# A change to a kernel

A Trainium2 kernel in raw Bass. Each change is traced through the code before it is run; then its result is given, and at the end why.

## The inputs

From the reference program:

~~~python
D_MODEL = 2048
BATCH = 1
SEQ = 256
DEPTH = 2
CHUNK = 64
N_META = 16
Q_BLOCK = 128
N_MIXERS = 2
RMS_EPS = 1e-6
DA_HEADS = 8
DA_HEAD_DIM = D_MODEL // (2 * DA_HEADS)
DA_V_DIM = 2 * DA_HEAD_DIM
ROPE_THETA = 500000.0
ROPE_DIM = DA_HEAD_DIM // 4
POOL_WINDOWS = (2, 4, 8, 16)
POOL_GROUPS = len(POOL_WINDOWS)
POOL_GROUP_DIM = D_MODEL // POOL_GROUPS
N_ATTN_LAYERS = (DEPTH + 1) // 2
N_POOL_LAYERS = DEPTH // 2
DEPTH_2 = 1
PLE_DIM = 256
NORM_EPS = 1e-6
RW_HEADS = 16
RW_HEAD_DIM = 64
RW_WIDTH = RW_HEADS * RW_HEAD_DIM
RW_DECAY_LORA = 64
RW_A_LORA = 64
RW_GATE_LORA = 160
RW_GN_EPS = 64e-5
RW_COLS = 3 * RW_WIDTH + RW_DECAY_LORA + RW_A_LORA + RW_GATE_LORA
RW_SPLITS = (RW_WIDTH, 2 * RW_WIDTH, 3 * RW_WIDTH, 3 * RW_WIDTH + RW_DECAY_LORA, 3 * RW_WIDTH + RW_DECAY_LORA + RW_A_LORA)
MLA_HEADS = 8
MLA_Q_RANK = 512
MLA_KV_RANK = 512
MLA_NOPE = 128
MLA_ROPE = 64
MLA_V = 128
MLA_COLS = MLA_Q_RANK + MLA_KV_RANK + MLA_ROPE
ROPE_BASE = 10000.0
D_FF = 5632
def setup_inputs(seed=0):
    out = dict(first_inputs(seed))
    for name, value in second_inputs(seed + 1).items():
        if name != "x":
            out[name + "_2"] = value
    return out
def setup_inputs(seed=0):
    import zlib
    import numpy as np
    out = dict(_drawn_inputs(seed))
    spreads = {}
    factors = {'pre_mix_norm_2': 2.904,
     'rw_w2_2': 8.0,
     'rw_k_k_2': 7.636,
     'rw_lnx_w_2': 35.959,
     'rw_lnx_b_2': 36.711,
     'mla_q_norm_2': 8.0,
     'mla_kv_norm_2': 8.0,
     'post_mix_norm_2': 5.35,
     'pre_ffn_norm_2': 4.68,
     'conv_b_2': 4.758,
     'post_ffn_norm_2': 22.845,
     'ple_norm_2': 30.396}
    for name, (base, spread) in spreads.items():
        noise = np.random.default_rng([zlib.crc32(name.encode()), seed]).standard_normal(out[name].shape)
        drawn = base * np.exp(spread * noise) if base else spread * noise
        out[name] = __import__('jax').numpy.asarray(drawn.astype(out[name].dtype))
    for name, factor in factors.items():
        out[name] = (out[name] * factor).astype(out[name].dtype)
    return out
~~~

## The kernel

This version passes the check below. Parts that the changes do not touch are left out, as marked.

~~~python
from contextlib import ExitStack
import math
import numpy as np
import concourse.bass as bass
from concourse import mybir
F32 = mybir.dt.float32
F32R = mybir.dt.float32r
I32 = mybir.dt.int32
ALU = mybir.AluOpType
ACT = mybir.ActivationFunctionType
AX = mybir.AxisListType
P = 128
D = 2048
META = 16
SEQ = 256
# ... lines 16 to 18 left out
SLOT_N = 512
# ... lines 20 to 27 left out
RW_N = 64
# ... lines 29 to 32 left out
MLA_SCALE = 192 ** -0.5
# ... lines 34 to 46 left out
    ("lnx_w", 8), ("lnx_b", 8), ("q_norm", 4), ("kv_norm", 4), ("post_mix", 16), ("pre_ffn", 16),
    ("conv_w", 3 * 88), ("conv_b", 88), ("post_ffn", 16), ("inv_freq", 1), ("rope_sign", 1),
]
PARAM, N_PARAMS = {}, 0
for _name, _count in PARAMS_OF:
    PARAM[_name] = N_PARAMS
    N_PARAMS += _count
# ... lines 54 to 60 stand in the diff
        at[name] = (n, n + count)
        n += count
    return at, n
def stage_consts():
    def fill(table, parts):
        at, n = columns(table)
        out = np.zeros((P, n), np.float32)
        for name, (a, b) in at.items():
            out[:, a:b] = parts[name]
        return out
    p = np.arange(P)
    head = (p[:, None] // 64 == p[None, :] // 64).astype(np.float32)
    base = fill(CONSTS_OF, {"ident": np.eye(P), "ones": np.ones((P, P)), "head_ones": head})
    inv = np.float32(500000.0) ** (-np.arange(0, 32, 2, dtype=np.float32) / np.float32(32))
    ang = (np.arange(ROWS, dtype=np.float32)[:, None] * inv[None, :]).astype(np.float32)
    ang = ang[:, p % 16].T
    sign = np.where(p % 32 < 16, -1.0, 1.0)[:, None]
    first = fill(CONSTS_FIRST, {"rope_cos": np.cos(ang), "rope_sin": np.sin(ang) * sign})
    i, t = (p % 64)[:, None], np.arange(64)[None, :]
    parts = {"before": i < t, "upto": i <= t, "after": i > t, "eye": i == t}
# ... lines 81 to 87 stand in the diff
def at(value, i, step):
    return value if i is None else i * step + value
class Steps:
    def __init__(self, engine, sem):
        self.engine, self.sem, self.n, self.turn, self.per = engine, sem, 0, None, 0
    def did(self, instruction):
        instruction.then_inc(self.sem, 1)
        self.n += 1
        self.settle()
# ... lines 97 to 99 left out
        self.turn, self.per, self.start = turn, per, self.n
    def leave(self, turns):
        assert self.n - self.start == self.per, f"a turn has {self.n - self.start} steps"
        self.n = self.start + self.per * turns
        self.turn = None
class Chip:
    def __init__(self, nc, ctx):
# ... lines 107 to 115 left out
        self.consts = self.sb(ctx, "consts", [P, columns(CONSTS_OF)[1]])
        self.small = self.sb(ctx, "small", [P, 64])
        self.ps = ctx.enter_context(nc.psum_tensor("banks", [P, 8, 512], F32))
# ... lines 119 to 121 left out
    def sem(self, name):
        if name not in self.names:
            self.names[name] = self.ctx.enter_context(self.nc.semaphore(name))
        return self.names[name]
    def const(self, name):
        a, b = columns(CONSTS_OF)[0][name]
        return self.consts[:, a:b]
    def param(self, name, k, rows=P):
        return self.params[0:rows, PARAM[name] + k:PARAM[name] + k + 1]
def wide(table, n):
    return table.unsqueeze(1).to_broadcast([P, n, table.shape[1]])
# ... lines 133 to 147 left out
def products(c, pe, n, x, tiles, outs, cols, first, last, i=None, step=0, ready=None, each=False, before=None, halves=(0, 1), used=True, single=None):
# ... lines 149 to 224 left out
def sum_squares(c, pe, acc, bank, cols, ready, value, done):
    pe.wait_ge(ready, value)
    n = cols.stop - cols.start
    for j in range(4):
        m = pe.matmul(c.ps[:, bank, 0:n], c.const("ones"), acc[:, j, cols], start=j == 0, stop=j == 3)
    m.then_inc(done, 1)
def root(c, act, bank, out, cols, ready, value, done, width=D, eps="eps", at=0):
    act.wait_ge(ready, value)
    act.activation(out[:, cols], c.ps[:, bank, at:at + cols.stop - cols.start], ACT.Sqrt,
                   bias=c.eps[eps], scale=1.0 / width).then_inc(done, 1)
# ... lines 235 to 254 left out
def begin_act(c, act, cols, g_pre):
# ... lines 256 to 263 left out
    act.copy(c.small[:, 4:5], c.eps["eps"])
# ... lines 265 to 282 left out
def boundary_dve(c, dve, st, t, b, norm, cols, g_pre, between, gained=None):
    dve.wait_ge(c.sem("root_done"), norm + 1)
    st.did(dve.reciprocal(t["rs"][:, cols], t["sd"][:, cols]))
# ... lines 286 to 367 left out
def h_sums_pe(c, pe, cols, squares):
    pe.wait_ge(c.sem("squares_ready"), squares)
    for bank, a, part in spare(cols):
        m = pe.matmul(c.ps[:, bank, a:a + part.stop - part.start], c.const("ones"), c.y[:, 0, part], start=True, stop=True)
    m.then_inc(c.sem("stats_done"), 1)
def pre_root_act(c, act, t, norm, cols):
    act.wait_ge(c.sem("stats_done"), norm + 1)
    for bank, a, part in spare(cols):
        m = act.activation(t["sd"][:, part], c.ps[:, bank, a:a + part.stop - part.start], ACT.Sqrt, bias=c.eps["eps"], scale=1.0 / D)
    m.then_inc(c.sem("root_done"), 1)
def pre_root_dve(c, dve, st, t, norm, cols):
    dve.wait_ge(c.sem("root_done"), norm + 1)
    st.did(dve.reciprocal(t["rs"][:, cols], t["sd"][:, cols]))
# ... lines 381 to 394 left out
def y_sums_begin_pe(c, pe, t, base, cols, bank, a):
    pe.wait_ge(c.sem("y_added"), Y_ADDED * (base // 4) + (3 if base == 12 else 4))
    for j in range(2 if base == 12 else 1):
        pe.matmul(c.ps[:, bank, a:a + cols.stop - cols.start], c.const("ones"), t["acc"][:, j, cols], start=j == 0, stop=False)
def y_sums_end_pe(c, pe, t, base, cols, bank, a):
    for j in range(4):
        pe.wait_ge(c.sem("y_squared"), Y_SQUARED * (base // 4) + 3 + j + 1)
        m = pe.matmul(c.ps[:, bank, a:a + cols.stop - cols.start], c.const("ones"), t["sq"][:, j, cols], start=False, stop=j == 3)
# ... lines 403 to 420 left out
def gained(c, act, chunk, j, cols, g_post, src):
    k = 4 * chunk + j
    return act.activation(c.y[:, k, cols], src, ACT.Copy, scale=c.param(g_post, k))
def sqrt_table(c, act):
    act.activation(c.small[:, 5:6], c.small[:, 4:5], ACT.Sqrt)
def y_take_act(c, act, chunk, done, cols, base, t, g_post):
    n, half = cols.stop - cols.start, 4 * (chunk % 2)
    bank = lambda j: c.ps[:, half + j, 0:n]
    if chunk == 2:
        act.wait_ge(c.sem("y_added"), Y_ADDED * (base // 4) + 1)
    if chunk < 3:
        act.wait_ge(c.sem("slot_used"), done)
        act.activation((t["sq"] if chunk else t["acc"])[:, :, cols], c.ps[:, half:half + 4, 0:n], ACT.Square).then_inc(c.sem("y_squared"), 1)
# ... lines 434 to 439 left out
    for j in range(4):
# ... lines 441 to 444 left out
        act.activation(t["sq"][:, j, cols], bank(j), ACT.Square).then_inc(c.sem("y_squared"), 1)
# ... lines 446 to 450 left out
def y_add_dve(c, dve, chunk, cols, base, t):
# ... lines 452 to 455 left out
    dve.tensor_tensor(t["acc"][:, :, cols], t["acc"][:, :, cols], t["sq"][:, :, cols], ALU.add).then_inc(c.sem("y_added"), 1)
# ... lines 457 to 477 left out
SCALE = 128 ** -0.5
# ... lines 479 to 493 left out
    sp.dma_start(t["first"][:], a["consts_first"]).then_inc(c.sem("consts_in"), 16)
    slot(3)
def attn_pe(c, t, pe):
    ps, S = c.ps, c.sem
# ... lines 498 to 515 left out
    def begin_sums():
        pe.wait_ge(S("consts_in"), 32)
        pe.wait_ge(S("squares_ready"), 1)
        for j in range(2):
            m = pe.matmul(ps[:, 7, 0:ROWS], c.const("ones"), c.y[:, j, :], start=j == 0, stop=j == 1)
        m.then_inc(S("stats_done"), 1)
        pe.wait_ge(S("lam_steps"), 1)
        pe.matmul(ps[:, 4, 0:2], c.const("ones"), t["lam"][:, 0:2], start=True, stop=True).then_inc(S("lam_steps"), 1)
    def head(h, i, proj, cur, old):
# ... lines 525 to 564 left out
        if old:
# ... lines 566 to 569 left out
            for j in range(tiles):
                m = pe.matmul(ps[:, 5 if cur else 7, 0:ROWS], c.const("ones"), t["osq"][:, j, :], start=j == 0, stop=j == tiles - 1)
# ... lines 572 to 579 left out
        if cur:
# ... lines 581 to 583 left out
            idt = c.const("ident")
# ... lines 585 to 604 left out
def attn_act(c, t, act):
    ps, S = c.ps, c.sem
    begin_act(c, act, slice(0, ROWS), "pre0")
    def head(h, i, proj, cur, old):
# ... lines 609 to 616 left out
        if h == 0:
            root(c, act, 7, t["sd"], slice(0, ROWS), S("stats_done"), 1, S("root_done"))
# ... lines 619 to 622 left out
        if cur:
# ... lines 624 to 629 left out
            for comp in range(2):
                if comp and proj:
                    sp(6)
                for q, a, b, keys in BLOCKS:
                    s = SCORES_AT[q]
                    m = act.activation(t["p"][a:b, comp, q, 0:keys], ps[a:b, 4 + comp, s:s + keys], ACT.Exp,
                                       bias=t["st"][a:b, 6 + 3 * comp + q:7 + 3 * comp + q], scale=SCALE,
# ... lines 637 to 649 left out
        if old:
            w("osum_done", h - 1)
            act.activation(t["so"][:], ps[:, 5 if cur else 7, 0:ROWS], ACT.Sqrt, bias=c.eps["eps"],
# ... lines 653 to 676 left out
    S = c.sem
# ... lines 678 to 683 left out
def attn_dve(c, t, dve, st):
    ps, S = c.ps, c.sem
# ... lines 686 to 693 left out
    first, _ = columns(CONSTS_FIRST)
    cos = t["first"][0:32, first["rope_cos"][0]:first["rope_cos"][1]]
    sin = t["first"][0:32, first["rope_sin"][0]:first["rope_sin"][1]]
    wide32 = lambda x, n: x.unsqueeze(1).to_broadcast([32, n, ROWS])
# ... lines 698 to 706 left out
    def head(h, i, proj, cur, old):
# ... lines 708 to 710 left out
        if proj:
# ... lines 712 to 715 left out
            if h == 0:
                dve.wait_ge(S("root_done"), 1)
                st.did(dve.reciprocal(t["rs"][:], t["sd"][:]))
# ... lines 719 to 734 left out
                m = dve.tensor_reduce(t["st"][a:b, q:q + 4:3], ps[a:b, 4:6, s:s + keys], AX.X, ALU.max)
            st.did(m)
            dve.tensor_scalar(t["st"][:, 6:12], t["st"][:, 0:6], -SCALE, None, ALU.mult).then_inc(S("negmax_ready"), 1)
# ... lines 738 to 748 left out
        if cur:
# ... lines 750 to 754 left out
            st.did(dve.reciprocal(t["st"][:, 18:24], t["st"][:, 12:18]))
            st.did(dve.tensor_scalar(t["st"][:, 21:24], t["st"][:, 21:24], t["lam"][:, 4:5], None, ALU.mult))
# ... lines 757 to 783 left out
        if old:
            w("oroot_done", h - 1)
            st.did(dve.reciprocal(t["ro"][:], t["so"][:]))
# ... lines 787 to 810 left out
    S = c.sem
# ... lines 812 to 840 left out
POOL_FROM = [ROWS - SEQ - width for width in POOL_WINDOWS]
def mid_act(c, t, act):
    S = c.sem
# ... lines 844 to 846 left out
    root(c, act, 0, t["sd"], R, S("stats_done"), 2, S("root_done"))
# ... lines 848 to 874 left out
    root(c, act, 0, t["sd"], BOTH, S("stats_done"), 4, S("root_done"))
    split_hi(c, act, n0 + 18)
    boundary_act(c, act, 2, BOTH, "pre_mix", {1: lambda: split_hi(c, act, FIRST_SLOT["rw_down"] + 3)})
def mid_pool(c, t, pool, st, a):
    S = c.sem
    R = slice(0, ROWS)
    for g, width in enumerate(POOL_WINDOWS):
# ... lines 882 to 885 left out
        src, flip, f = u, 0, POOL_FROM[g]
        for n in range(g + 1):
            s, dst = 2 ** n, t["sums"][flip]
            pool.tensor_copy(dst[:, :, f:f + s], src[:, :, f:f + s])
            st.did(pool.tensor_tensor(dst[:, :, f + s:], src[:, :, f + s:], src[:, :, f:ROWS - s], ALU.add))
            src, flip = dst, 1 - flip
        if g:
            pool.wait_ge(S("mixed_ready"), g)
        st.did(pool.tensor_scalar(t["mixed"][:, :, BOTH], src[:, :, BOTH], 1.0 / width, None, ALU.mult))
# ... lines 895 to 897 left out
    S, ps = c.sem, c.ps
# ... lines 899 to 948 left out
CHUNKS = SEQ // RW_N
# ... lines 950 to 952 left out
def angles_begin_dve(c, t, dve, st):
    parts = (6.28125, 2029 * 2.0 ** -20, 2 * math.pi - 6.28125 - 2029 * 2.0 ** -20)
# ... lines 955 to 960 left out
    for part in parts:
        st.did(dve.scalar_tensor_tensor(out=x[:], in0=turns[:], scalar=-part, in1=x[:], op0=ALU.mult, op1=ALU.add))
# ... lines 963 to 967 left out
    st.did(dve.scalar_tensor_tensor(out=x[:], in0=x[:], scalar=math.pi / 2, in1=t["turn"][:], op0=ALU.add, op1=ALU.subtract))
    dve.tensor_scalar(x[:], x[:], pi, -pi, ALU.min, ALU.max).then_inc(c.sem("angles_ready"), 1)
def shifted(c, dve, st, t, half, tiles, mu, mu_at, out, taken, split=None, behind=None):
# ... lines 971 to 980 left out
        lo_part(c, dve, behind, 0)
    for j in range(tiles):
        m = dve.scalar_tensor_tensor(out=out[:, j, :], in0=out[:, j, :], scalar=c.param(mu, mu_at + j),
                                     in1=z[:, j, 1:257], op0=ALU.mult, op1=ALU.add)
    m.then_inc(c.sem(taken + "_out"), 1)
    dve.wait_ge(c.sem(taken + "_out"), turn)
def mask_of(t, name):
    a, b = columns(CONSTS_RW)[0][name]
# ... lines 989 to 1002 stand in the diff
    ps, S = c.ps, c.sem
    first_two_pe(c, pe, FIRST_SLOT["rw_down"], c.xa, 2, BOTH, 3, [(banks(c, 0, SEQ)[:3], BOTH), (banks(c, 1, SEQ), BOTH)])
    t4 = lambda s: [(k, 4 * s + k) for k in range(4)]
    ones = c.const("head_ones")
    at_, cuts = [slice(0, 64), slice(64, 128)], [slice(64 * x, 64 * x + 64) for x in range(CHUNKS)]
    def head_sums(src, bank, done):
        for j in range(4):
            m = pe.matmul(ps[:, bank + j // 2, 256 * (j % 2):256 * (j % 2) + 256], ones, src[:, j, :], start=True, stop=True)
        m.then_inc(S(done), 1)
    for b in range(2):
# ... lines 1013 to 1015 left out
        for s in range(4 if b else 0):
            products(c, pe, n + s, c.xa, t4(s), banks(c, 1, SEQ), BOTH, s == 0, s == 3)
            if s == 0:
                pe.wait_ge(S("centred_squared"), 1)
                norm_sums(c, pe, t, t["sq"], "vars_done")
            if s == 2:
                norm_back(c, pe, t, t["sq"], 2)
        def small(slot, parts):
# ... lines 1024 to 1026 left out
            for j in range(4):
                a = slice(j * P, j * P + P)
                for w, y, z in ((w_hi, x_hi, 0), (w_hi, x_lo, 1), (w_lo, x_hi, 2)):
                    for bank, k, x, rows, first, last in parts:
                        out = ps[:, bank + j // 2, 256 * (j % 2):256 * (j % 2) + 256]
                        m = pe.matmul(out, w[rows, k, a], y[rows, x, :], start=first and z == 0, stop=last and z == 2)
# ... lines 1033 to 1037 left out
        for s in range(4):
            if s == 1:
# ... lines 1040 to 1043 left out
                norm_sums(c, pe, t, t["bon"], "kk_summed")
# ... lines 1045 to 1047 left out
            if s == 3:
                norm_back(c, pe, t, t["bon"], 2 * b + 1)
        small(n + 9, [(0, 1, 1, slice(0, P), True, False), (0, 2, 2, slice(0, P), False, True)])
        pe.wait_ge(S("rw_taken"), 3 * b + 2)
        for s in range(4):
            products(c, pe, n + 10 + s, c.xa, t4(s), banks(c, 1, SEQ), BOTH, s == 0, s == 3)
            if s == 2:
                pe.wait_ge(S("bonus_in"), b + 1)
                head_sums(t["bon"], 2, "bonus_summed")
# ... lines 1057 to 1059 left out
        def grams(src, base):
            for j in range(4):
                for x in range(CHUNKS):
                    for p in range(2):
                        u = unit(j, x // 2, p)
                        m = pe.matmul(ps[at_[x % 2], base + u // 4, 128 * (u % 4):128 * (u % 4) + 128],
                                      src[at_[p], j, cuts[x]], t["ar"][at_[p], j, x, :], start=True, stop=True)
# ... lines 1067 to 1083 left out
        for level in range(1, 6):
            v = 2 * (5 * b + level - 1)
            pe.wait_ge(S("masked_ready"), 5 * b + level)
            if level == 1:
                pe.wait_ge(S("grams_taken"), 3 * b + 2)
            for g in range(2):
                if level > 1:
# ... lines 1091 to 1097 left out
            if level == 1:
                pe.wait_ge(S("grams_taken"), 3 * b + 3)
            for g in range(2):
                pe.wait_ge(S("t_ready"), v + g + 1)
                for u in range(8 * g, 8 * g + 8):
                    for q in range(2):
                        cut = slice(64 * (u % 8), 64 * (u % 8) + 64)
                        if level < 5:
# ... lines 1106 to 1110 left out
        for src, base in ((t["bt"], 0), (t["kt"], 2), (t["v"], 4)):
            for j in range(4):
                for cc in range(2):
                    out = ps[:, base + j // 2, 128 * (2 * (j % 2) + cc):128 * (2 * (j % 2) + cc) + 128]
                    part = src[:, j, 128 * cc:128 * cc + 128]
                    if base == 4:
                        m = pe.matmul(out, part, mask_of(t, "centre"), start=True, stop=True)
                    else:
                        m = pe.transpose(out, part, c.const("ident"))
# ... lines 1120 to 1130 left out
        for x in range(CHUNKS):
            q, cc, v = x % 2, x // 2, CHUNKS * b + x
            own = [(p, j, unit(j, cc, p), 4 * p + j, slice(64 * j, 64 * j + 64)) for j in range(4) for p in range(2)]
            if x:
                pe.wait_ge(S("state_ready"), 3 * b + x)
                for p, j, u, u8, cut in own:
                    m = pe.matmul(ps[at_[q], 4 + p, cut], t["ar"][at_[p], j, x, 0:64], t["state"][at_[p], j, :], start=True, stop=True)
# ... lines 1138 to 1141 left out
                for p, j, u, u8, cut in own:
                    m = pe.matmul(ps[at_[p], 2, cut], t["state"][at_[p], j, :], t["ar"][at_[p], j, x, 64:128], start=True, stop=True)
# ... lines 1144 to 1146 left out
            for p, j, u, u8, cut in own:
                rhs = t["pb"][at_[q], u8, :] if x else t["la"][at_[q], u, :]
# ... lines 1149 to 1152 left out
            if x < CHUNKS - 1:
                for pair in range(0, 8, 2):
                    for p, j, u, u8, cut in own[pair:pair + 2]:
                        pe.matmul(ps[at_[p], 1, cut], t["nb"][at_[q], u, :], t["sa"][at_[q], u8, :], start=True, stop=False)
# ... lines 1157 to 1159 left out
            for pair in range(0, 8, 2):
                for p, j, u, u8, cut in own[pair:pair + 2]:
                    pe.matmul(ps[at_[p], 3, cut], t["sa"][at_[q], u8, :], t["mr"][at_[q], u, :], start=True, stop=False)
# ... lines 1163 to 1165 left out
def rw_act(c, t, act):
    ps, S = c.ps, c.sem
# ... lines 1168 to 1171 left out
    first = FIRST_SLOT["rw_half0"]
# ... lines 1173 to 1182 left out
    for b in range(2):
# ... lines 1184 to 1190 left out
        for bank, out, name in ((0, t["w"], "w0"), (2, t["a"], "a0")):
            for j in range(4):
                m = act.activation(out[:, j, :], ps[:, bank + j // 2, 256 * (j % 2):256 * (j % 2) + 256], ACT.Sigmoid,
                                   bias=c.param(name, 4 * b + j))
        m.then_inc(S("wa_taken"), 1)
        act.wait_ge(S("rw_taken_out"), 3 * b + 1)
        if b:
            act.wait_ge(S("rw_out"), 1)
        for j in range(4):
            act.activation(t["bon"][:, j, :], t["k"][:, j, :], ACT.Square, scale=c.param("k_k", 4 * b + j))
        for j in range(4):
            m = act.activation(t["kk"][:, j, :], t["k"][:, j, :], ACT.Copy, scale=c.param("k_k", 4 * b + j))
# ... lines 1203 to 1209 stand in the diff
        act.activation(t["w"][:], t["w"][:], ACT.Exp, scale=-DECAY)
        act.activation(t["cs"][:], t["tt4"], ACT.Exp, scale=-DECAY).then_inc(S("act_step"), 1)
        act.wait_ge(S("act_step"), b + 2)
        act.activation(t["tt4"], t["tt4"], ACT.Exp, scale=DECAY).then_inc(S("exps_ready"), 1)
        split_hi(c, act, n + 10)
        split_hi(c, act, n + 11)
        act.wait_ge(S("slot_used"), n + 10)
# ... lines 1217 to 1220 left out
        act.copy(t["bon"][:], half(2)).then_inc(S("bonus_taken"), 1)
        split_hi(c, act, n + 15)
        split_hi(c, act, n + 16)
        for level in range(1, 6):
            for g in range(2):
                v = 2 * (5 * b + level - 1) + g + 1
                act.wait_ge(S("tm_done"), v)
                act.copy(t["tt"][:, 8 * g:8 * g + 8, :], ps[:, g, :].rearrange("p (u i) -> p u i", u=8)).then_inc(S("t_ready"), 1)
            if level == 1:
                split_hi(c, act, n + 17)
            if level == 3:
                split_hi(c, act, n + 18)
            if level == 5:
# ... lines 1234 to 1241 left out
        for x in range(CHUNKS):
            q, v = slice(64 * (x % 2), 64 * (x % 2) + 64), CHUNKS * b + x + 1
            act.wait_ge(S("sa_done"), v)
            act.copy(t["sa"][q], ps[q, 0, :].rearrange("p (u i) -> p u i", u=8)).then_inc(S("sa_taken"), 1)
            act.wait_ge(S("yt_done"), v)
            act.copy(t["yt"][:, :, 64 * x:64 * x + 64], ps[:, 3, 0:256].rearrange("p (j i) -> p j i", j=4)).then_inc(S("yt_copied"), 1)
            if x == 2:
                split_hi(c, act, n + 21)
        act.wait_ge(S("yt_added"), 3 * (b + 1))
# ... lines 1251 to 1257 stand in the diff
    pool.wait_ge(S("stats_done"), 5)
    pool.wait_ge(S("x_ready"), x_before(3))
    pool.dma_start(t["masks"][:], a["consts_rw"]).then_inc(S("consts_rw_in"), 16)
    masks, _ = columns(CONSTS_RW)
    k_a = PARAM["k_a"]
    st.did(pool.tensor_scalar(c.small[:, 8:16], c.params[:, k_a:k_a + 8], -1.0, 1.0, ALU.mult, ALU.add))
    for b in range(2):
# ... lines 1265 to 1279 left out
        for level in range(1, 6):
            if level > 1:
                pool.wait_ge(S("tm_done"), 2 * (5 * b + level - 1))
            mask = t["masks"][:, masks[f"level{level}"][0]:masks[f"level{level}"][1]]
            pool.tensor_tensor(t["lm"][:], t["ll"][:], wide(mask, 16), ALU.mult).then_inc(S("masked_ready"), 1)
def rw_dve(c, t, dve, st):
    ps, S = c.ps, c.sem
    n = FIRST_SLOT["rw_down"]
    masks, _ = columns(CONSTS_RW)
    mask = lambda name, k=16: wide(t["masks"][:, masks[name][0]:masks[name][1]], k)
# ... lines 1290 to 1295 left out
    st.did(dve.reciprocal(t["rs"][:, BOTH], t["sd"][:, BOTH]))
# ... lines 1297 to 1312 left out
    for b in range(2):
# ... lines 1314 to 1322 left out
        src, dst, other = t["w"][:], t["cs"][:], t["tt4"]
        for level in range(6):
            s, a, d = 2 ** level, by_chunk(src), by_chunk(dst)
            dve.tensor_copy(d[:, :, 0:s], a[:, :, 0:s])
            st.did(dve.tensor_tensor(d[:, :, s:], a[:, :, s:], a[:, :, 0:RW_N - s], ALU.add))
            src, dst, other = dst, other, dst
            if level in (0, 2):
# ... lines 1330 to 1337 stand in the diff
        dve.wait_ge(S("key_scaled"), b + 1)
        shifted(c, dve, st, t, 1, 4, "mu_rkv", 4 * b, t["r"], "rw_taken", n + 10, n + 11)
        lo_part(c, dve, n + 11, 1)
        dve.wait_ge(S("norm_spread"), 2 * b + 1)
        st.did(dve.tensor_tensor(t["kk"][:], t["kk"][:], half(2), ALU.mult))
        for j in range(4):
            m = dve.scalar_tensor_tensor(out=t["bon"][:, j, :], in0=t["r"][:, j, :], scalar=c.param("r_k", 4 * b + j),
# ... lines 1345 to 1354 left out
        dve.tensor_copy(t["ends"][:], t["cs"][:].rearrange("p j (x i) -> p j x i", x=CHUNKS)[:, :, :, RW_N - 1])
# ... lines 1356 to 1379 left out
        for level in range(1, 6):
            for g in range(2):
                v = 2 * (5 * b + level - 1) + g + 1
                dve.wait_ge(S("xy_done"), v)
                us = slice(8 * g, 8 * g + 8)
                if level < 5:
# ... lines 1386 to 1389 left out
            if level == 1:
                split_lo(c, dve, n + 16)
            elif level < 4:
                lo_part(c, dve, n + 17, level - 2)
            else:
                lo_part(c, dve, n + 18, level - 4)
            if level == 2:
                kept_take(c, dve, t, 6 * b + 1)
            if level == 4:
                kept_take(c, dve, t, 6 * b + 2)
        split_lo(c, dve, n + 19)
        st.did(dve.tensor_tensor(t["bon"][:], t["bon"][:], t["v"][:], ALU.mult))
# ... lines 1402 to 1407 left out
        for x in range(CHUNKS):
            q, v = slice(64 * (x % 2), 64 * (x % 2) + 64), CHUNKS * b + x + 1
            if x:
                dve.wait_ge(S("p_done"), 3 * b + x)
                dve.tensor_tensor(t["pb"][q].rearrange("p (q j) i -> p q j i", q=2), lv[q, :, :, x // 2, :],
# ... lines 1413 to 1415 left out
            if x < CHUNKS - 1:
                end = t["ends"][:, :, x:x + 1].to_broadcast([P, 4, RW_N])
                grown = ps[:, 1, 0:256].rearrange("p (j i) -> p j i", j=4)
                dve.wait_ge(S("ds_done"), 3 * b + x + 1)
                if x:
                    st.did(dve.tensor_tensor(t["state"][:], t["state"][:], grown, ALU.add))
                    grown = t["state"][:]
                dve.tensor_tensor(t["state"][:], grown, end, ALU.mult).then_inc(S("state_ready"), 1)
# ... lines 1424 to 1429 left out
            if x:
                y_added(x)
            if x == 1:
                lo_part(c, dve, n + 20, 1)
            if x == 2:
                lo_part(c, dve, n + 21, 0)
            if x == 3:
# ... lines 1437 to 1443 stand in the diff
    st.did(dve.tensor_tensor(t["yt"][:], t["yt"][:], c.ps[:, 2:4, :].rearrange("p b (j r) -> p (b j) r", j=2), ALU.mult))
    for j in range(4):
        m = dve.tensor_scalar(t["yt"][:, j, :], t["yt"][:, j, :], c.param("lnx_w", 4 * b + j),
                              c.param("lnx_b", 4 * b + j), ALU.mult, ALU.add)
    m.then_inc(c.sem("rw_normed"), 1)
def rw_gated(c, t, pool, st, b):
    pool.wait_ge(c.sem("rw_normed"), b + 1)
    st.did(pool.tensor_tensor(t["yt"][:], t["yt"][:], t["bon"][:], ALU.add))
# ... lines 1452 to 1455 left out
def mla_pe(c, t, rw, pe):
    ps, S = c.ps, c.sem
    n = FIRST_SLOT["mla_in"]
    low_bank = lambda x: ps[:, 4 - 4 * x, SEQ:2 * SEQ]
    def low_sums(x):
        pe.wait_ge(S("low_squared"), x + 2)
        tiles = 4 if x else 1
        for j in range(tiles):
            m = pe.matmul(low_bank(x), c.const("ones"), t["sq4"][:, j, :], start=j == 0, stop=j == tiles - 1)
        m.then_inc(S("low_summed"), 1)
    for x in range(2):
# ... lines 1467 to 1470 left out
        for s in range(4):
# ... lines 1472 to 1474 left out
            if s == x == 0:
                pe.wait_ge(S("centred_squared"), 2)
                norm_sums(c, pe, rw, rw["sq"], "vars_done")
            if (x, s) == (0, 2):
                norm_back(c, pe, rw, rw["sq"], 4)
# ... lines 1480 to 1492 left out
    def v_turned(x):
        pe.wait_ge(S("up_taken"), x + 1)
        for j in range(4):
            for kb in range(2):
                m = pe.transpose(ps[:, V_BANK[x] + kb, P * j:P * j + P], t["vt4"][:, j, P * kb:P * kb + P], c.const("ident"))
        m.then_inc(S("v_turned"), 1)
    def scores(h):
        e, bank = h % 2, h % 2
        rows = slice(64 * e, 64 * e + 64)
        for b in range(2):
            out = ps[:, bank, SEQ * b:SEQ * b + P * (b + 1)]
            pe.matmul(out, t["qn"][:, h, P * b:P * b + P], t["kn"][:, h, 0:P * (b + 1)], start=True, stop=False)
            m = pe.matmul(out, t["qp"][rows, h // 2, P * b:P * b + P], t["kpe"][rows, 0:P * (b + 1)], start=False, stop=True)
        m.then_inc(S("mla_scores"), 1)
    def turned(h):
        bank = 2 + h % 2
        pe.wait_ge(S("mla_probs"), h + 1)
        pe.transpose(ps[:, bank, 0:P], t["pm"][:, h % 2, 0, 0:P], c.const("ident"))
        pe.transpose(ps[:, bank, P:2 * P], t["pm"][:, h % 2, 1, 0:P], c.const("ident"))
        pe.transpose(ps[:, bank, 2 * P:3 * P], t["pm"][:, h % 2, 1, P:2 * P], c.const("ident")).then_inc(S("mla_turned"), 1)
# ... lines 1513 to 1536 left out
def mla_act(c, t, rw, act):
    ps, S = c.ps, c.sem
    n = FIRST_SLOT["mla_in"]
    def low_root(x):
        act.wait_ge(S("low_summed"), x + 1)
        act.activation(t["low_rs"][:, x, :], ps[:, 4 - 4 * x, SEQ:2 * SEQ], ACT.Sqrt, bias=c.eps["eps"], scale=1.0 / 512).then_inc(S("low_rooted"), 1)
    for m in range(2, 10):
        split_hi(c, act, n + m)
        if m == 2:
            rw_root(c, rw, act, 1)
# ... lines 1547 to 1581 left out
    def exps(h):
# ... lines 1583 to 1585 left out
        for i, (b, a, z, keys) in enumerate(MLA_BLOCKS):
            m = act.activation(t["pm"][a:z, h % 2, b, 0:keys], ps[a:z, h % 2, SEQ * b:SEQ * b + keys], ACT.Exp,
                               bias=t["ms"][a:z, h % 2, 2 + b:3 + b], scale=MLA_SCALE, accum_out=t["ms"][a:z, h % 2, 4 + b:5 + b])
# ... lines 1589 to 1606 left out
def mla_pool(c, t, rw, pool, st):
    rw_gated(c, rw, pool, st, 1)
# ... lines 1609 to 1611 left out
def mla_dve(c, t, rw, dve, st):
    ps, S = c.ps, c.sem
# ... lines 1614 to 1622 left out
    rw_finish(c, rw, dve, st, 1, lambda m: split_lo(c, dve, n + m))
# ... lines 1624 to 1642 left out
    st.did(dve.reciprocal(t["low_rs"][:, 0, :], t["low_rs"][:, 0, :]))
# ... lines 1644 to 1646 left out
    for x in range(7):
# ... lines 1648 to 1658 left out
        if x == 1:
            dve.wait_ge(S("low_rooted"), 2)
            st.did(dve.reciprocal(t["low_rs"][:, 1, :], t["low_rs"][:, 1, :]))
# ... lines 1662 to 1681 left out
    def probs(h):
        dve.wait_ge(S("mla_exps"), h + 1)
        ms = t["ms"][:, h % 2, :]
        st.did(dve.reciprocal(ms[:, 6:8], ms[:, 4:6]))
# ... lines 1686 to 1711 left out
    S = c.sem
# ... lines 1713 to 1727 left out
        first = n + 8 + 12 * (k - 2)
# ... lines 1729 to 1736 left out
def mix_act(c, t, act):
    S = c.sem
# ... lines 1739 to 1756 left out
        first = n + 8 + 12 * (k - 2)
# ... lines 1758 to 1768 left out
    root(c, act, 0, t["sd"], BOTH, S("stats_done"), 6, S("root_done"))
# ... lines 1770 to 1772 left out
    S, ps = c.sem, c.ps
# ... lines 1774 to 1796 left out
        first = n + 8 + 12 * (k - 2)
# ... lines 1798 to 1818 left out
def ffn_pe(c, t, pe):
    S = c.sem
# ... lines 1821 to 1842 left out
    def ple(half):
# ... lines 1844 to 1846 left out
        for chunk in range(2):
# ... lines 1848 to 1851 left out
            for tile, rows in enumerate(ROW_TILES):
                out = c.ps[:, E_BANK[2 * half + chunk] + tile, :]
                for k in range(2):
                    pe.matmul(out, t["ple_hi"][:, k, rows], w_hi[:, 2 * k + chunk, :], start=k == 0, stop=False)
                    pe.matmul(out, t["ple_hi"][:, k, rows], w_lo[:, 2 * k + chunk, :], start=False, stop=False)
                    m = pe.matmul(out, t["ple_lo"][:, k, rows], w_hi[:, 2 * k + chunk, :], start=False, stop=k == 1)
# ... lines 1858 to 1870 left out
    def gate(slot, chunk, s, which=None):
# ... lines 1872 to 1875 left out
        parts = [(c.ps[:, GATE_BANK[chunk] + tile, :], tile, slice(0, SLOT_N)) for tile in range(2)]
        if chunk == 3:
            parts[1:] = [(c.ps[:, LAST_BANK[z], 0:SEQ], 1, cols) for z, cols in enumerate(LAST_PARTS)]
# ... lines 1879 to 1885 left out
        if which is not None:
            pe.wait_ge(S("lo_done"), 2 * n + 2)
            return tile_products(parts[which], range(4))
        for half in range(2):
            pe.wait_ge(S("lo_done"), 2 * n + half + 1)
            ks = range(2 * half, 2 * half + 2)
            if slot == half == 0:
                pe.wait_ge(S("x_hi_ready"), KT * 4 + 1)
                for out, tile, cols in parts:
# ... lines 1895 to 1897 left out
                for out, tile, cols in parts:
# ... lines 1899 to 1902 left out
            for part in parts:
# ... lines 1904 to 1915 left out
    def turned(tile):
        for x in range(4):
            pe.wait_ge(S("ple_gated"), (1, 2, 2, 3, 3, 4, 5, 6)[4 * tile + x])
            for k in range(4):
                out = c.ps[:, H_BANK[4 * tile + x], P * k:P * k + P]
                turn = c.h[:, 4 * x + k, META + P * tile:META + P * tile + P]
                if (tile, x) in BY_DIAGONAL:
                    m = pe.matmul(out, turn, c.const("ident"), start=k == 0, stop=False)
                else:
                    m = pe.transpose(out, turn, c.const("ident"))
# ... lines 1926 to 1942 left out
GATE_BANK, E_BANK = [2, 0, 4, 6], [0, 4, 0, 6]
# ... lines 1944 to 1957 left out
    at = {"sum": 34, "root": 36, "rs": 38}[what] + tile
    return c.small[:, at:at + 1]
def conv_param(c, tap, tile, i):
    first = PARAM["conv_b"] if tap == 3 else PARAM["conv_w"] + 88 * tap
    return c.params[:, bass.ds(at(first + tile, i, 4), 1)] if i is not None else c.params[:, first + tile:first + tile + 1]
def ffn_act(c, t, act):
    S = c.sem
    n = FIRST_SLOT["ffn"]
    def scaled(x, f, i):
# ... lines 1967 to 1969 left out
        for j in range(4):
            tile = 44 * x + 4 * f + j
            m = act.activation(t["conv"][x][:, j, :], t["up"][x][:, j, 2:], ACT.Identity,
                               bias=conv_param(c, 3, tile, i), scale=conv_param(c, 2, tile, i))
# ... lines 1974 to 2012 left out
    def taken(x):
# ... lines 2014 to 2017 left out
        act.activation((t["sq"] if x else t["acc"])[:, :, BOTH], y, ACT.Square).then_inc(S("y_squared"), 1)
# ... lines 2019 to 2036 left out
    for j in range(4):
# ... lines 2038 to 2041 left out
        act.activation(t["sq"][:, j, BOTH], c.y[:, 12 + j, BOTH], ACT.Square).then_inc(S("y_squared"), 1)
    with_gain(2)
    root(c, act, 4, t["sd"], BOTH, S("stats_done"), 8, S("root_done"), at=SEQ)
# ... lines 2045 to 2055 left out
    def squared(x, tile, cols=None):
        aside = (t["acc"], t["sq"], t["tmp"], t["ff"])[x][:].rearrange("p k r -> p (k r)")[:, of_chunk(tile)]
# ... lines 2058 to 2061 left out
    def rooted(tile):
        act.wait_ge(S("squares_ready"), 5 + tile)
        act.activation(row_norm(c, "root", tile), row_norm(c, "sum", tile), ACT.Sqrt, bias=c.eps["eps"],
# ... lines 2065 to 2087 left out
    act.activation(c.small[:, 7:8], c.small[:, 4:5], ACT.Sqrt)
# ... lines 2089 to 2093 left out
    S = c.sem
# ... lines 2095 to 2103 left out
def ffn_dve(c, t, dve, st):
    S, ps = c.sem, c.ps
# ... lines 2106 to 2203 left out
        st.did(dve.scalar_tensor_tensor(out=t["ff"][:, 3, 0:SEQ], in0=part, scalar=1.0, in1=part, op0=ALU.mult, op1=ALU.mult,
                                        accum_out=row_sums(c, 4, 1)))
# ... lines 2206 to 2208 left out
    def reciprocal(tile):
        dve.wait_ge(S("root_done"), 9 + tile)
        st.did(dve.reciprocal(row_norm(c, "rs", tile), row_norm(c, "root", tile)))
# ... lines 2212 to 2230 left out
    reciprocal(0)
# ... lines 2232 to 2245 left out
    reciprocal(1)
    dve.tensor_scalar(diagonal(t), c.const("ident"), row_norm(c, "rs", 1), None, ALU.mult).then_inc(S("squares_ready"), 1)
# ... lines 2248 to 2258 left out
def program(nc, a):
    with ExitStack() as ctx:
        c = Chip(nc, ctx)
        c.turns, c.kept = {}, 0
        c.eps = {"eps": c.small[:, 0:1], "rw": c.small[:, 1:2]}
# ... lines 2264 to 2266 left out
        consts = c.sb(ctx, "consts_first", [P, columns(CONSTS_FIRST)[1]])
        rope = {f"{x}2": consts[:, a:a + SEQ] for x in ("cos", "sin") for a in [columns(CONSTS_FIRST)[0][f"rope_{x}"][0]]}
        with ExitStack() as first:
            c.xb = [c.sb(first, f"xb_{x}", [P, KT, ROWS], F32R) for x in ("hi", "lo")]
            with ExitStack() as scope:
# ... lines 2272 to 2276 left out
                t["attn"]["sd"] = t["attn"]["so"]
# ... lines 2278 to 2280 left out
                t["attn"]["sq"] = t["attn"]["a"][:, 0:4 * ROWS].rearrange("p (k r) -> p k r", k=4)
            with ExitStack() as scope:
                t["mid"] = place(scope, [
                    ("acc", [P, 4, ROWS]), ("sq", [P, 4, ROWS]), ("tmp", [P, 4, ROWS]),
# ... lines 2285 to 2290 left out
                m["rs"], m["sd"], m["first"], m["mixed"] = m["rs_mid"], m["sd_mid"], consts, m["sq"]
        with ExitStack() as second:
            lasting = place(second, [("kpe", [P, SEQ]), ("rs_2", [P, ROWS]), ("sd_2", [P, ROWS])]) | rope
            lasting["rs"], lasting["sd"] = lasting["rs_2"], lasting["sd_2"]
            spare = c.y[:].rearrange("p k r -> p (k r)")[:, 8 * ROWS:]
            tiles = lambda x: x.rearrange("p (j r) -> p j r", j=4)
            units = lambda x: x.rearrange("p (u i) -> p u i", i=RW_N)
            with ExitStack() as scope:
                m = t["rw"] = place(scope, [
                    ("masks", [P, columns(CONSTS_RW)[1]]), ("lora_hi", [P, 3, SEQ], F32R), ("lora_lo", [P, 3, SEQ], F32R),
                    ("ar_flat", [P, 4 * 4 * 2 * RW_N]), ("pb", [P, 8, RW_N]), ("sa", [P, 8, RW_N]), ("state", [P, 4, RW_N]),
                    ("ends", [P, 4, 4])] + [(f"rw_tile{n}", [P, 4 * SEQ]) for n in range(11)])
                m.update(lasting)
                m["ar"] = m["ar_flat"].rearrange("p (j x s) -> p j x s", j=4, x=CHUNKS)
                m["lora"] = m["ar_flat"][:, 0:3 * SEQ].rearrange("p (j r) -> p j r", j=3)
                flat = [m[f"rw_tile{n}"][:] for n in range(11)]
                for n, name in enumerate(("bt", "kt", "v", "bon", "g", "r", "k", "a", "w", "cs", "kk")):
                    m[name] = tiles(flat[n])
                for n, name in enumerate(("la", "mr", "mk", "ll", "xx", "yy")):
                    m[name] = units(flat[5 + n])
                m["nb"], m["nk"], m["nv"] = m["ll"], m["xx"], units(spare[:, 0:4 * SEQ])
                m["yt"], m["sq"] = m["bt"], m["kt"]
                m["tt"], m["tt4"] = units(spare[:, 0:4 * SEQ]), tiles(spare[:, 0:4 * SEQ])
# ... lines 2314 to 2316 left out
            late = place(second, [(f"late_{n}", [P, 4, ROWS]) for n in ("acc", "sq", "tmp")])
            late = {n: late[f"late_{n}"] for n in ("acc", "sq", "tmp")}
# ... lines 2319 to 2342 left out
        S = c.sem
# ... lines 2344 to 2350 left out
        def _(pe):
# ... lines 2352 to 2355 left out
            rw_pe(c, t["rw"], pe)
            mla_pe(c, t["mla"], t["rw"], pe)
# ... lines 2358 to 2360 left out
        def _(act):
# ... lines 2362 to 2366 left out
            rw_act(c, t["rw"], act)
            mla_act(c, t["mla"], t["rw"], act)
# ... lines 2369 to 2371 left out
        def _(dve):
# ... lines 2373 to 2377 left out
            rw_dve(c, t["rw"], dve, st)
            mla_dve(c, t["mla"], t["rw"], dve, st)
# ... lines 2380 to 2382 left out
        def _(pool):
# ... lines 2384 to 2386 left out
            rw_pool(c, t["rw"], pool, st, a)
            mla_pool(c, t["mla"], t["rw"], pool, st)
            ffn_pool(c, t["ffn"], pool, st, a)
def channels(v):
    return np.ascontiguousarray(v.reshape(-1, P).T)
def slots(w, cols=SLOT_N):
    k, n = w.shape
    s = w.reshape(k // (SLOT_K * P), SLOT_K, P, n // cols, cols).transpose(3, 0, 2, 1, 4)
    return np.ascontiguousarray(s).reshape(-1, P, SLOT_K, cols)
def pack_weights(x):
    out = np.zeros((N_SLOTS, P, SLOT_K, SLOT_N), np.float32)
    def put(name, parts):
        n = FIRST_SLOT[name]
        for part in parts:
# ... lines 2401 to 2404 left out
    put("attn_in", [slots(np.concatenate([w[:, a, h], w[:, a + 1, h]], 1)) for h in range(HEADS) for a in (0, 2)])
# ... lines 2406 to 2412 left out
    rw, mla, gate = w[:, :3360], w[:, 3360:4448], w[:, 4448:]
    pe = np.concatenate([np.arange(0, 16), np.arange(32, 48), np.arange(16, 32), np.arange(48, 64)])
    down = np.zeros((D, SLOT_N), np.float32)
    down[:, 0:288] = rw[:, 3072:]
# ... lines 2417 to 2419 left out
    for b in range(2):
        n = FIRST_SLOT[f"rw_half{b}"]
        s = slice(512 * b, 512 * b + 512)
        for r, first in ((1, n), (0, n + 5), (2, n + 10)):
            out[first:first + 4] = slots(rw[:, RW_WIDTH * r:][:, s])
# ... lines 2425 to 2431 left out
    put("mla_q", [slots(np.concatenate([q[:, :, 0:128].reshape(512, -1), q[:, :, 128:][:, :, pe].reshape(512, -1)], 1))])
    kv = x["mla_w_kv_up_2"][0].reshape(512, MLA_HEADS, 256)
    put("mla_kv", [slots(np.concatenate([kv[:, :, 0:128].reshape(512, -1), kv[:, :, 128:].reshape(512, -1)], 1))])
    branch = np.concatenate([x["w_branch_rw_2"][0], x["w_branch_mla_2"][0]], 0)
    whole = lambda m: np.ascontiguousarray(m.reshape(KT, P, P).transpose(1, 0, 2)).reshape(1, P, SLOT_K, SLOT_N)
# ... lines 2437 to 2462 left out
def pack_params(x):
    out = np.zeros((P, N_PARAMS), np.float32)
# ... lines 2465 to 2476 left out
    put("mu_lora", channels(np.concatenate([mu[3072:], np.zeros(96, np.float32)])))
    for name, of in (("w0", "rw_w0_2"), ("a0", "rw_a0_2"), ("k_k", "rw_k_k_2"), ("k_a", "rw_k_a_2"), ("lnx_w", "rw_lnx_w_2"),
                     ("lnx_b", "rw_lnx_b_2"), ("r_k", "rw_r_k_2"), ("q_norm", "mla_q_norm_2"), ("kv_norm", "mla_kv_norm_2"),
                     ("post_mix", "post_mix_norm_2"), ("pre_ffn", "pre_ffn_norm_2"), ("conv_b", "conv_b_2"),
                     ("post_ffn", "post_ffn_norm_2")):
# ... lines 2482 to 2484 left out
    p = np.arange(P)
    put("inv_freq", (np.float32(10000.0) ** (-(2 * ((p % 16) + 16 * (p // 32 % 2))).astype(np.float32) / np.float32(64)))[:, None])
    put("rope_sign", np.where(p % 32 < 16, -1.0, 1.0)[:, None])
    return out
def kernel(**inputs):
    import concourse.bacc as bacc
    from concourse.bass_utils import run_bass_kernel_spmd
    x = {n: np.asarray(v) for n, v in inputs.items()}
    base, first, rw = stage_consts()
    rows = np.concatenate([x["meta_tokens"], x["x"][0]], 0)
    arrays = {
        "weights": pack_weights(x), "params": pack_params(x), "consts": base, "consts_first": first, "consts_rw": rw,
        "h0": np.ascontiguousarray(rows.reshape(ROWS, KT, P).transpose(2, 1, 0)),
        "ple_in": np.ascontiguousarray(x["p_2"][0, 0].reshape(SEQ, 2, P).transpose(2, 1, 0)),
        "ple_gain": np.ascontiguousarray(x["ple_norm_2"][0].reshape(2, 2 * SLOT_N)),
        "positions": np.ascontiguousarray(x["positions_2"]),
# ... lines 2501 to 2508 left out
    return np.ascontiguousarray(out).reshape(1, SEQ, D)
~~~

## The check

Each version is built for the chip and then run in the instruction-level simulator with its race detector on. The run must end, and the outputs must be finite and agree with the reference within bounds. A version can fail by a data race, a semaphore race, a deadlock, NaN or inf, wrong values, a read of memory that it has not written, or a refusal by the build. The simulator fills memory that was never written with NaN and refuses most reads of bytes that still belong to an earlier tile.

## Change 1, to the kernel above

~~~diff
--- before.py
+++ after.py
@@ -54,7 +54,7 @@
 CONSTS_OF = [("ident", 128), ("ones", 128), ("head_ones", 128)]
 CONSTS_FIRST = [("rope_cos", ROWS), ("rope_sin", ROWS)]
 CONSTS_RW = [("before", 64), ("upto", 64), ("after", 64), ("eye", 64), ("level0_t", 64)] + [
-    (f"level{n}", 64) for n in range(6)] + [("head_sel", 40), ("centre", 128)]
+    (f"level{n}", 64) for n in range(6)] + [("head_sel", 32), ("centre", 128)]
 def columns(table):
     at, n = {}, 0
     for name, count in table:
@@ -81,7 +81,7 @@
     for n in range(6):
         b = 2 ** n
         parts[f"level{n}"] = (i // (2 * b) == t // (2 * b)) & (i // b % 2 == 1) & (t // b % 2 == 0)
-    parts["head_sel"] = 8 + p[:, None] // 64 == np.arange(40)[None, :]
+    parts["head_sel"] = p[:, None] // 64 == np.arange(32)[None, :]
     parts["centre"] = np.eye(P) - head / RW_N
     parts["level0_t"] = (t // 2 == i // 2) & (t % 2 == 1) & (i % 2 == 0)
     return base, first, fill(CONSTS_RW, parts)
@@ -989,14 +989,15 @@
     return t["masks"][:, a:b]
 def norm_sums(c, pe, t, src, done):
     for j in range(4):
-        m = pe.matmul(c.ps[0:32, 2, 0:SEQ], mask_of(t, "head_sel")[:, 8 - 2 * j:40 - 2 * j], src[:, j, :], start=j == 0, stop=j == 3)
+        m = pe.matmul(c.ps[32 * j:32 * j + 32, 2, 0:SEQ], mask_of(t, "head_sel"), src[:, j, :], start=True, stop=True)
     m.then_inc(c.sem(done), 1)
 def norm_back(c, pe, t, src, count):
     pe.wait_ge(c.sem("norm_inverted"), count)
-    for j in range(4):
+    for j in (0, 2, 1, 3):
+        rows = slice(32 * j, 32 * j + 32)
         for p in range(2):
-            spread = c.const("ident")[0:32, 2 * j + p:2 * j + p + 1].to_broadcast([32, 64])
-            m = pe.matmul(c.ps[64 * p:64 * p + 64, 2 + j // 2, 256 * (j % 2):256 * (j % 2) + 256], spread, src[0:32, 0, :],
+            spread = c.const("ident")[rows, 32 * j + p:32 * j + p + 1].to_broadcast([32, 64])
+            m = pe.matmul(c.ps[64 * p:64 * p + 64, 2 + j // 2, 256 * (j % 2):256 * (j % 2) + 256], spread, src[rows, 0, :],
                           start=True, stop=True)
     m.then_inc(c.sem("norm_spread"), 1)
 def rw_pe(c, t, pe):
@@ -1203,7 +1204,7 @@
         m.then_inc(S("kk_squared"), 1)
         split_hi(c, act, n + 7)
         act.wait_ge(S("kk_summed"), b + 1)
-        act.activation(t["bon"][0:32, 0, :], ps[0:32, 2, 0:SEQ], ACT.Sqrt).then_inc(S("kk_rooted"), 1)
+        act.activation(t["bon"][:, 0, :], ps[:, 2, 0:SEQ], ACT.Sqrt).then_inc(S("kk_rooted"), 1)
         split_hi(c, act, n + 8)
         split_hi(c, act, n + 9)
         act.wait_ge(S("logs_ready"), b + 1)
@@ -1251,7 +1252,7 @@
         act.activation(t["sq"][:], t["yt"][:], ACT.Square).then_inc(S("centred_squared"), 1)
 def rw_root(c, t, act, b):
     act.wait_ge(c.sem("vars_done"), b + 1)
-    act.activation(t["sq"][0:32, 0, :], c.ps[0:32, 2, 0:SEQ], ACT.Sqrt, bias=c.eps["rw"][0:32],
+    act.activation(t["sq"][:, 0, :], c.ps[:, 2, 0:SEQ], ACT.Sqrt, bias=c.eps["rw"],
                    scale=1.0 / RW_N).then_inc(c.sem("vars_rooted"), 1)
 def rw_pool(c, t, pool, st, a):
     S = c.sem
@@ -1330,8 +1331,8 @@
                 split_lo(c, dve, n + (7 if level == 0 else 8))
             if level == 1:
                 dve.wait_ge(S("kk_rooted"), b + 1)
-                st.did(dve.tensor_scalar(t["bon"][0:32, 0, :], t["bon"][0:32, 0, :], 1e-12, None, ALU.max))
-                dve.reciprocal(t["bon"][0:32, 0, :], t["bon"][0:32, 0, :]).then_inc(S("norm_inverted"), 1)
+                st.did(dve.tensor_scalar(t["bon"][:, 0, :], t["bon"][:, 0, :], 1e-12, None, ALU.max))
+                dve.reciprocal(t["bon"][:, 0, :], t["bon"][:, 0, :]).then_inc(S("norm_inverted"), 1)
         dve.tensor_tensor(t["w"][:], src, t["w"][:], ALU.subtract).then_inc(S("logs_ready"), 1)
         split_lo(c, dve, n + 9)
         dve.wait_ge(S("slot_used"), n + 9)
@@ -1437,7 +1438,7 @@
                 lo_part(c, dve, n + 21, 1)
 def rw_finish(c, t, dve, st, b, split):
     dve.wait_ge(c.sem("vars_rooted"), b + 1)
-    dve.reciprocal(t["sq"][0:32, 0, :], t["sq"][0:32, 0, :]).then_inc(c.sem("norm_inverted"), 1)
+    dve.reciprocal(t["sq"][:, 0, :], t["sq"][:, 0, :]).then_inc(c.sem("norm_inverted"), 1)
     split(3)
     split(4)
     dve.wait_ge(c.sem("norm_spread"), 2 * b + 2)
~~~

### Trace

1. Hunks, in order.
 - `CONSTS_OF`/`CONSTS_RW`: `head_sel` shrinks from 40 to 32 columns, so `centre` moves down 8.
 - `stage_consts`: `head_sel` is now one at column p//64.
 - `norm_sums`: four matmuls to `c.ps[32*j:32*j+32, 2, 0:SEQ]`, each `start=True, stop=True`.
 - `norm_back`: j order 0, 2, 1, 3; operands at partitions 32j:32j+32; outputs in banks 2 and 3 as before.
 - `rw_act`: the Sqrt from bank 2 into `bon[:, 0, :]` covers 128 partitions.
 - `rw_root`: the Sqrt into `sq[:, 0, :]` covers 128 partitions, with the whole `c.eps["rw"]` as bias.
 - `rw_dve`, `rw_finish`: max and reciprocal cover 128 partitions.
 - No semaphore count changes.

2. Table size. Six level tables and five others of 64 make 704 columns; 704+40+128 = 872 before and 704+32+128 = 864 after. `masks` is placed with `columns(CONSTS_RW)[1]`, `fill` uses the same table, and `mask_of` looks names up. `centre` becomes 736:864 on both sides. The DRAM declaration is in left-out lines. The printed users all follow the table.

3. Do the sums land in the right rows? Before, window `8-2*j:40-2*j` put head p//64 of tile j at row 2j+p//64. Now tile j writes rows 32j..32j+31, with the head at 32j+p//64 and 30 rows of exact zero. For j=0 that is rows 0 and 1; j=1, rows 32 and 33; j=3, rows 96 and 97. No accumulation across j is needed. The Trainium skill's PSUM page clears written-bits per bank and written quadrant, so the four `start=True` instructions are independent. All 128 partitions of columns 0:256 are written before the Sqrt, so no NaN remains from unwritten PSUM.

4. Does the inverse lookup match? `ident[rows, 32*j+p]` has its one at partition 32j+p. For j=3, p=1, column 97 within rows 96:128 selects row 97, the sum of the upper head of tile 3. The output is `ps[64:128, 3, 256:512]`, the same place as before. Reordering j does not alter where `half(2)` and `ps[:, 2:4, :]` find the values. `norm_spread` is still incremented once, on the last matmul (j=3, p=1).

5. Can a zero row turn into inf? In the kk path Sqrt gives 0, max gives 1e-12, reciprocal gives 1e12, and the matmul multiplies that by 0 from `ident`. All terms are finite. The old block had rows 8..31 in that state. In the variance path a zero row gives sqrt(64e-5), near 0.025, reciprocal near 40. Both are finite. The fill of `c.small[:, 1:2]` is in left-out lines; the name in `c.eps` spans all partitions, but the printed text does not show the memset.

6. Are the extra partitions 32..127 ordered? In `bon`, ACT's Square writes every partition. PE reads every partition in `norm_sums` before `m.then_inc(kk_summed)`. ACT waits `kk_summed >= b+1`; DVE waits `kk_rooted >= b+1`; its max goes through `st.did`; its reciprocal raises `norm_inverted`; PE waits counts 1, 2, 3, 4 at `2*b+1`, 2, 4. These waits are not tied to partitions. DVE rewrites `bon` after `norm_spread >= 2*b+1`. Matmul completion in program order, which the skill's TensorE page states, lets the last increment cover all four column tiles.

7. Same question for `sq` and bank 2. `sq` is squared in full, then `centred_squared`, `vars_done`, `vars_rooted` and `norm_inverted` follow in turn. Earlier users of bank 2, such as `ps[at_[p], 2, cut]` and the `a0` sigmoid, span all partitions, and the wait that freed rows 0..31 is on whole instructions. For the variance pass, ACT's Square waits `yt_added >= 3*(b+1)`, after the DVE additions. The new quadrants are therefore behind the same waits.

8. Legality. Sums: K=128, M=32, N=256, output starts 0, 32, 64, 96. Back: K=32, M=64, row starts 0, 32, 64, 96 and column starts 0, 64. The skill's TensorE page allows tile starts at 0/32/64/96, with lhsT and rhs on the same rows, as here. N=256 fp32 is 1 KiB, inside a bank. ACT and DVE operands start at 0. Whether the builder has its own limit at 96 is not visible.

9. Do different row tiles now meet in one PSUM bank? Issue order:
 - j=0: row tile 0, bank 2, partitions 0:64 then 64:128.
 - j=2: row tile 64, bank 3, the same two.
 - j=1: row tile 32, bank 2, columns 256:512.
 - j=3: row tile 96, bank 3.

 Adjacent groups always alternate banks. Yet j=0,p=0 and j=1,p=0 share bank 2 and quadrants 0-1 with three instructions between and no semaphore. The PSUM page says different row tiles must not access one bank at the same time, and row tiles may run concurrently. On silicon this is a real exposure, since spacing is not a wait.

10. Does that exposure decide the check? The bytes are disjoint (0:256 against 256:512), both writers are on the PE queue, and completion is in program order. No second engine touches banks 2 and 3 until `norm_spread`. A detector of unordered accesses has one ordered stream here; only one that models array concurrency would object. That model is not shown, so the suspicion stays open but not established.

11. Weighing. Indices, zero rows and semaphore values close. The riskiest new access is `src[rows, 0, :]` into shared bank 2 from row tiles 0 and 32; the line nearest to closing it is `for j in (0, 2, 1, 3):`, with queue order behind it. The second risk is a builder limit at partition 96. The forecast is a pass with clear reservation; a bank conflict would be the likeliest failure.

Verdict before the run: it passes the check (chance of passing: 60 in 100).

### Result

The version failed with a data race.

~~~text
PsumBankConflict: PSUM bank conflict (core 0): PE WRITE(banks) and the earlier PE WRITE(banks) both use PSUM bank 2, partitions 0-31, and nothing orders them: the earlier instruction is PE instruction #7127 and engine PE is only synchronized with PE instructions through #7006. PSUM collision: two Tensor Engine matmuls from different row tiles (stationary operands at SBUF partitions 0 and 32, tiling mode 32x64) write the same PSUM bank quadrant (partitions 0-63 and 0-63) without ordering. The PE array runs different row tiles of one tiling mode concurrently; on trn2 this is NRT error 1004 (PSUM_COLLISION) at 4 or more fp32 columns per matmul and silently wrong sums at 1-2 columns.
Prior Instruction I-5331 :  PE Matmult wait:S[norm_inverted]>=1 out=[dt.float32@banks_set+1024:[[4096, 64], [1, 256]]] in=[dt.float32@rw_tile3_sb_set:[[1024, 32], [1, 256]], dt.float32@consts_sb_set:[[384, 32], [0, 64]]] start_tensor_calc=True stop_tensor_calc=True tile_size=(32, 64) tile_position=(0, 0) 
Current Instruction I-5335 :  PE Matmult out=[dt.float32@banks_set+1280:[[4096, 64], [1, 256]]] in=[dt.float32@rw_tile3_sb_set+32768:[[1024, 32], [1, 256]], dt.float32@consts_sb_set+12320:[[384, 32], [0, 64]]] start_tensor_calc=True stop_tensor_calc=True tile_size=(32, 64) tile_position=(32, 0) 
~~~

## Trying a fix

Step 9 found it: I-5331 is j=0, p=0 (offset 1024, row tile 0) and I-5335 is j=1, p=0 (offset 1280, row tile 32), both in bank 2. A repair must make j=1 and j=3 wait for completion of j=0 and j=2.

~~~diff
--- before.py
+++ after.py
@@ -995,4 +995,7 @@
     pe.wait_ge(c.sem("norm_inverted"), count)
     for j in (0, 2, 1, 3):
+        if j == 1:
+            m.then_inc(c.sem("norm_half"), 1)
+            pe.wait_ge(c.sem("norm_half"), count)
         rows = slice(32 * j, 32 * j + 32)
         for p in range(2):
~~~

At j=1, `m` is the last matmul of j=2, so its increment covers both row tiles of the first pair. The calls come in the order 1, 2, 3, 4, so `count` matches one increment per call, and each later increment follows the preceding wait. Within either pair the banks differ. `norm_spread` keeps its counts. One new semaphore and its left-out reset are small risks; a hidden conflict with a neighbouring matmul is the larger one. Chance of passing: 88 in 100.

The patched version passed the check.

The run confirms that completion of j=2 before j=1 orders both pairs, bank 3's included; the patched version was not run on a chip. The patch cures the fault and keeps the change's layout, giving up overlap between the pairs. Making j=1 wait for j=2, in another bank, is slightly more than needed. "A repair must make j=1 and j=3 wait" is too strong: contracting all 128 rows would put every j in one row tile. The "left-out reset" is a guess.

## Why change 1 failed

The rule is on the Trainium skill's PSUM page: TensorE writes from different row tiles must not meet in one bank × quadrant at the same time, disjoint columns or not. The kernel before the change was protected by `src[0:32, 0, :]`, one row tile for every j. At 256 columns a chip is exposed too: the page measured the error from 4 columns up. This kernel on a chip: not run.

The trace in hindsight. Step 10 went wrong. Step 9 had named the pair and its rule, but step 10 set them aside with "The bytes are disjoint (0:256 against 256:512), both writers are on the PE queue, and completion is in program order."

It assumed that queue order separates two matmuls. Completing in order does not prevent overlapping. That only a detector which models array concurrency would object was true, and the message shows that this one does; that the model was not printed was no ground for expecting a pass.

Step 11 repeats the error: it takes `for j in (0, 2, 1, 3):`, "with queue order behind it", as nearly closing the exposure, and neither orders the two writes.

The code showed it: `rows = slice(32 * j, 32 * j + 32)` beside bank `2 + j // 2`. By the same arithmetic j=2 and j=3 (row tiles 64 and 96) share bank 3, which step 9 listed but did not call a conflict. No run showed that pair failing; the wait in the patched version orders it as well.

Step 10's "No second engine touches banks 2 and 3 until `norm_spread`" is not established by the printed lines. Step 8's doubt about partition 96 is settled: the patched version keeps a row tile and an output that start there, and it built and passed.

To carry over. When a change moves matmul operands to new start partitions with K below 128, list row tile, tiling mode, PSUM bank and output quadrants for every matmul: two row tiles of one tiling mode in one bank × quadrant need a wait or an explicit drain between them, and neither disjoint columns nor issue spacing replaces it.
